# A change to a kernel

A Trainium2 kernel in raw Bass. Each change is traced through the code before it is run; then its result is given, and at the end why.

## The inputs

From the reference program:

~~~python
D_MODEL = 1024
BATCH = 1
SEQ = 1024
DEPTH = 1
DEC_BATCH = 8
DEC_SEQ = 8
PAST_LEN = 2048
PAGE_SIZE = 128
HEAD_DIM = 64
MIX_WIDTH = D_MODEL
ATT_HEADS = MIX_WIDTH // (2 * HEAD_DIM)
ATT_KV_HEADS = ATT_HEADS // 4
ATT_GROUP = ATT_HEADS // ATT_KV_HEADS
WINDOW = 128
ATT_BLOCK = WINDOW
ATT_Q = ATT_HEADS * HEAD_DIM
ATT_KV = ATT_KV_HEADS * HEAD_DIM
DN_HEADS = 8
DN_DK = HEAD_DIM
DN_DV = HEAD_DIM
DN_WIDTH = DN_HEADS * DN_DV
DN_QKV = 2 * DN_HEADS * DN_DK + DN_WIDTH
CONV_W = 4
DN_CHUNK = 64
IN_WIDTH = ATT_Q + 2 * ATT_KV + DN_QKV + DN_WIDTH + 2 * DN_HEADS
N_KEYS = 128
N_EXPERTS = N_KEYS * N_KEYS
PEER_HEADS = 8
PEER_QDIM = 256
PEER_TOPK = 16
PEER_BLOCK = 256
PLE_DIM = 256
EPS = 1e-6
kernel_name = 'hymba_swa_gdn_peer_step'
~~~

The reference program's inputs, by name, type and shape:

~~~text
x_prompt: float32 [1, 1024, 1024]
x_sample: float32 [8, 8, 1024]
p_prompt: float32 [1, 1, 1024, 256]
p_sample: float32 [1, 8, 8, 256]
cache_swa_k: float32 [1, 8, 128, 2, 64]
cache_swa_v: float32 [1, 8, 128, 2, 64]
state_conv: float32 [1, 8, 3, 1536]
state_delta: float32 [1, 8, 8, 64, 64]
norm_mix: float32 [1, 1024]
w_in: float32 [1, 1024, 2832]
conv_w: float32 [1, 4, 1536]
attn_sinks: float32 [1, 8]
dn_a_log: float32 [1, 8]
dn_dt_bias: float32 [1, 8]
dn_norm: float32 [1, 64]
w_out: float32 [1, 1024, 1024]
norm_ffn: float32 [1, 1024]
peer_wq: float32 [1, 1024, 2048]
peer_keys1: float32 [1, 8, 128, 128]
peer_keys2: float32 [1, 8, 128, 128]
peer_u: float32 [1, 16384, 1024]
peer_v: float32 [1, 16384, 1024]
norm_ple: float32 [1, 1024]
ple_in: float32 [1, 256, 1024]
ple_gate: float32 [1, 1024, 1024]
norm_final: float32 [1024]
~~~

## The kernel

This version passes the check below. Parts that the changes do not touch are left out, as marked.

~~~python
import concourse.bass as bass
from concourse import mybir
from contextlib import ExitStack
F32 = mybir.dt.float32
I32 = mybir.dt.int32
U32 = mybir.dt.uint32
ALU = mybir.AluOpType
ACT = mybir.ActivationFunctionType
AXX = mybir.AxisListType.X
P = 128
D = 1024
KD = D // P
SEQ = 1024
TILES = SEQ // P
DB, DS = 8, 8
NS = DB * DS
ALLT = TILES + 1
# ... lines 18 to 22 left out
DQKV = 3 * DH * HD
CB = DQKV // P
TAPS = 4
C_K, C_V, C_DN = 512, 640, 768
C_Z = C_DN + DQKV
C_AB = C_Z + DH * HD
INW = C_AB + 2 * DH
NK = 128
NEXP = NK * NK
PH, TOPK = 8, 16
SLOTS = PH * TOPK
# ... lines 34 to 40 left out
def mixer_block(nc, sems, a, out, h_rows):
    with ExitStack() as ctx:
        def sb(name, shape, dt=F32):
            return ctx.enter_context(nc.sbuf_tensor(name, shape, dt))
        def sem(name):
            return sems.enter_context(nc.semaphore("mixer_" + name))
        bank = [ctx.enter_context(nc.psum_tensor(f"mbank{b}", [P, 512], F32)) for b in range(8)]
        w_in = sb("w_in_sb", [P, KD, INW])
        w_flat = w_in[:, :, :].rearrange("p k n -> p (k n)")
        w_out = sb("w_out_sb", [P, KD, D])
        ident = sb("m_ident", [P, P])
# ... lines 52 to 69 left out
        one = sb("m_one", [P, 1])
# ... lines 71 to 73 left out
        aT = sb("aT_sb", [P, KD, P])
        attT = sb("att_T", [P, 4, P])
        cin = sb("cin_sb", [P, CB, TAPS - 1 + P])
# ... lines 77 to 89 left out
        rows = sb("dn_rows", [P, 6, 512])
# ... lines 91 to 115 left out
        at = [0]
# ... lines 117 to 147 left out
        def _(sp):
            sp.dma_start(x[:, :], a["x_prompt"][0, 0:P, :]).then_inc(s["x_in"], 16)
            wv = a["w_in"][0].rearrange("(k p) n -> p k n", p=P)
            for k in range(KD):
                sp.dma_start(w_in[:, k, C_DN:C_Z], wv[:, k, C_DN:C_Z]).then_inc(s["w_dn_in"], 16)
            sp.dma_start(w_in[:, :, C_Z:INW], wv[:, :, C_Z:INW]).then_inc(s["w_in_in"], 16)
# ... lines 154 to 158 left out
            sp.dma_start(w_in[:, :, C_K:C_DN], wv[:, :, C_K:C_DN]).then_inc(s["w_in_in"], 16)
# ... lines 160 to 165 left out
            def tile(i):
                sp.wait_ge(s["gram_ps"], i + 1)
                sp.sem_inc(s["sp_passed"], 1)
                sp.dma_start(x_res[:, :], a["x_prompt"][0, bass.ds(i * P, P), :]).then_inc(s["xres_in"], 16)
            def store(i):
                sp.wait_ge(s["h_ready"], i + 1)
                sp.sem_inc(s["sp_passed"], 1)
                sp.dma_start(h_rows[bass.ds(i * P, P), :], h[:, :]).then_inc(s["h_out"], 16)
            def next_x(i):
                sp.dma_start(x[:, :], a["x_prompt"][0, bass.ds(i * P + P, P), :]).then_inc(s["x_in"], 16)
# ... lines 176 to 178 left out
            with sp.Fori(1, TILES - 1) as i:
                store(i - 1)
                sp.wait_ge(s["h_out"], 16 * i)
                sp.sem_inc(s["sp_passed"], 1)
# ... lines 183 to 188 left out
            sp.wait_ge(s["h_out"], 16 * TILES)
# ... lines 190 to 194 left out
            sp.dma_start(x[0:NS, :], a["x_sample"].rearrange("b t d -> (b t) d")).then_inc(s["x_in"], 16)
# ... lines 196 to 216 left out
            sp.dma_start(x_res[0:NS, :], a["x_sample"].rearrange("b t d -> (b t) d")).then_inc(s["xres_in"], 16)
            sp.wait_ge(s["supd_done"], DB)
            for b in range(DB):
                for hh in range(DH):
# ... lines 221 to 228 stand in the diff
        @block.gpsimd
        def _(pool):
            g = nc.gpsimd
            g.memset(eps[:, :], EPS)
            g.memset(one[:, :], 1.0)
            g.memset(ident[:, :], 0.0)
            g.memset(cin[:, :, 0:TAPS - 1], 0.0)
# ... lines 236 to 238 left out
            g.affine_select(out=ident[:, :], in_=ident[:, :], compare_op=ALU.not_equal, fill=1.0,
                            base=0, pattern=[[-1, P]], channel_multiplier=1)
            pool.drain()
            pool.sem_inc(s["consts"], 1)
# ... lines 243 to 279 left out
            g.tensor_tensor(tri8[:, :], tri[:, 0:NS], same8[:, :], ALU.mult)
# ... lines 281 to 295 left out
            pool.sem_inc(s["consts"], 1)
# ... lines 297 to 301 left out
            pool.sem_inc(s["over_clear"], 1)
        @block.tensor
        def _(pe):
# ... lines 305 to 348 left out
            def front(i):
                x_T(i, P)
                pe.wait_ge(s["w_dn_in"], 16 * KD)
# ... lines 352 to 382 left out
            def tile(i, r, sampled, ahead, before):
# ... lines 384 to 537 left out
                else:
                    for c in range(PAIRS):
                        m = t.matmul(bank[1][:, c * P:(c + 1) * P], rows[0:r, 5, c * P:(c + 1) * P],
# ... lines 541 to 547 left out
                for c in range(4):
                    m = t.transpose(bank[5][:, c * P:c * P + r], dn[0:r, c * P:(c + 1) * P], ident[0:r, 0:r])
# ... lines 550 to 552 left out
            def sampled_attention():
                pe.wait_ge(s["cache_in"], 32)
                for b in range(DB):
                    m = t.transpose(bank[1 + b // 4][:, (b % 4) * P:(b % 4 + 1) * P], kc[:, b, :], ident[:, :])
# ... lines 557 to 568 left out
                for n in range(2 * DB):
                    t.transpose(bank[1][:, n * 32:(n + 1) * 32], ssc[0:32, n, 0:WIN], ident[0:32, 0:32])
                    m = t.transpose(bank[2][0:DS, n * 32:(n + 1) * 32], ssc[0:32, n, WIN:SKEYS], ident[0:32, 0:32])
# ... lines 572 to 586 left out
            pe.wait_ge(s["w_out_in"], 16 * 9)
            tile(0, P, False, True, False)
            with pe.Fori(1, TILES - 1) as i:
                tile(i, P, False, True, True)
# ... lines 591 to 600 stand in the diff
            out_products(TILES, NS)
        @block.scalar
        def _(act):
            ac = nc.scalar
# ... lines 605 to 611 left out
            with nc.allow_non_contiguous_dma(reason="small weights onto the partitions"):
                act.dma_start(g_mix[:, :], a["norm_mix"][0].rearrange("(k p) -> p k", p=P)).then_inc(s["const_in"], 16)
                for j in range(TAPS):
# ... lines 615 to 620 left out
            act.wait_ge(s["const_in"], 16 * (6 + 1 + TAPS + AH))
# ... lines 622 to 624 left out
            def x_rms(i, r):
                act.wait_ge(s["x_in"], 16 * (i + 1))
                ac.activation(aT[0:r, :, :].rearrange("p k t -> p (k t)"), x[0:r, :], ACT.Square, accum_out=st[0:r, 0:1])
                act.drain()
                ac.activation(st[0:r, 1:2], st[0:r, 0:1], ACT.Sqrt, scale=1.0 / D, bias=eps[0:r, :]).then_inc(s["rms"], 1)
            def conv_in(i, r, sampled, b):
                act.wait_ge(s["dqkv_ps"], 3 * i + b + 1)
                if sampled:
                    src = bank[6 + b % 2][:, :].rearrange("p (c t) -> p c t", c=4)[:, :, 0:r].rearrange("p c (q t) -> p c q t", t=DS)
                    for c in range(4):
                        dst = cin[:, b * 4 + c, 0:DB * 11].rearrange("p (q t) -> p q t", t=11)[:, :, 3:11]
                        m = ac.activation(dst, src[:, c], ACT.Copy)
                else:
                    m = ac.activation(cin[:, b * 4:b * 4 + 4, 3:3 + P],
                                      bank[6 + b % 2][:, :].rearrange("p (c t) -> p c t", c=4), ACT.Copy)
                m.then_inc(s["cin_ready"], 1)
            def queries(i, r, sampled):
                act.wait_ge(s["q_ps"], i + 1)
                if sampled:
                    for p in range(GRP):
                        m = ac.activation(qT_s[:, :, p, :], bank[2][:, p * P:p * P + NS].rearrange("p (b t) -> p b t", b=DB), ACT.Copy, scale=HD ** -0.5)
                else:
                    m = ac.activation(qT[:, :, 0:r], bank[2][:, :].rearrange("p (c t) -> p c t", c=GRP)[:, :, 0:r], ACT.Copy, scale=HD ** -0.5)
                m.then_inc(s["q_sb"], 1)
            def keys_values(i, r, sampled):
# ... lines 650 to 654 left out
                ac.activation(kv[0:r, :, :], bank[3][0:r, 0:256].rearrange("p (c t) -> p c t", c=2), ACT.Copy).then_inc(s["kv_sb"], 1)
# ... lines 656 to 673 left out
            def tile(i, r, sampled, ahead):
# ... lines 675 to 716 left out
                if not sampled:
# ... lines 718 to 721 left out
                    ac.activation(dist[:, 0:WIN], dist_old[:, :], ACT.Copy).then_inc(s["att_sb"], 1)
# ... lines 723 to 733 left out
                if not sampled:
                    act.wait_ge(s["y1_ps"], i + 1)
                    ac.activation(y1[0:r, :], bank[6][0:r, :], ACT.Copy).then_inc(s["y1_sb"], 1)
                    act.wait_ge(s["ty_ps"], i + 1)
                    ac.activation(ty[0:r, :], bank[7][0:r, :], ACT.Copy).then_inc(s["ty_sb"], 1)
# ... lines 739 to 743 left out
                ac.activation(rn[0:r, 1, 0:DH], rn[0:r, 0, 0:DH], ACT.Sqrt, scale=1.0 / HD, bias=eps[0:r, :]).then_inc(s["orms"], 1)
# ... lines 745 to 747 left out
                if sampled:
# ... lines 749 to 757 left out
                    ac.activation(spTn[0:DS, :, :], bank[2][0:DS, :].rearrange("p (n r) -> p n r", r=32), ACT.Copy).then_inc(s["pT_sb"], 1)
# ... lines 759 to 763 left out
                if not sampled and not ahead:
                    act.wait_ge(s["h_out"], 16 * i)
                act.wait_ge(s["dnT_ps"], i + 1)
                ac.activation(dnT[:, :, 0:r], bank[5][:, :].rearrange("p (c t) -> p c t", c=4)[:, :, 0:r], ACT.Copy).then_inc(s["dnT_sb"], 1)
# ... lines 768 to 783 left out
            front(TILES, NS, True)
            tile(TILES, NS, True, False)
        @block.vector
        def _(dve):
# ... lines 788 to 794 left out
            dve.wait_ge(s["const_in"], 16 * (6 + 1 + TAPS + AH))
# ... lines 796 to 800 left out
            def x_T(i, r):
                dve.wait_ge(s["xT_ps"], i + 1)
                for b in range(2):
                    m = v.tensor_tensor(aT[:, 4 * b:4 * b + 4, 0:r], bank[6 + b][:, :].rearrange("p (k t) -> p k t", k=4)[:, :, 0:r],
                                        bc(g_mix[:, 4 * b:4 * b + 4], r), ALU.mult)
                m.then_inc(s["aT_ready"], 1)
            def conv(i, sampled, b, taps):
                if taps[0] == 0:
                    dve.wait_ge(s["cin_ready"], 3 * i + b + 1)
                for j in taps:
                    for c in range(4 * b, 4 * b + 4):
                        if sampled:
                            src = cin[:, c, 0:DB * 11].rearrange("p (q t) -> p q t", t=11)[:, :, j:j + DS]
                            dst = cacc[:, c, 0:NS].rearrange("p (q t) -> p q t", t=DS)
                        else:
                            src, dst = cin[:, c, j:j + P], cacc[:, c, :]
                        if j == 0:
                            m = v.tensor_scalar(dst, src, cw[:, j, c:c + 1], None, ALU.mult)
                        else:
                            m = v.scalar_tensor_tensor(dst, src, cw[:, j, c:c + 1], dst, ALU.mult, ALU.add)
                    if j < TAPS - 1:
                        dve.drain()
                if b == 2 and taps[-1] == TAPS - 1:
                    m.then_inc(s["conv_done"], 1)
                    if not sampled:
                        dve.drain()
                        v.tensor_copy(cin[:, :, 0:TAPS - 1], cin[:, :, P:P + TAPS - 1])
            def front(i, r, sampled):
                x_norm(i, r)
                x_T(i, r)
                if sampled:
# ... lines 832 to 845 stand in the diff
                v.tensor_tensor(gt[0:r, 0, :], ab_raw[0:r, 0:DH], dtb[0:r, :], ALU.add)
                dve.drain()
                v.tensor_scalar(gt[0:r, 1, :], gt[0:r, 0, :], -1.0, None, ALU.mult)
                dve.drain()
# ... lines 850 to 852 left out
                v.tensor_scalar(gt[0:r, 3, :], gt[0:r, 3, :], 1.0, None, ALU.add)
                dve.drain()
                v.tensor_tensor(gt[0:r, 0, :], gt[0:r, 0, :], gt[0:r, 2, :], ALU.add)
# ... lines 856 to 863 left out
                if not sampled:
                    dve.wait_ge(s["score_ps"], i + 1)
                    for hh in range(AH):
                        m = v.scalar_tensor_tensor(sc[:, hh, :], dist[:, :], SLOPE[hh],
                                                   bank[hh // 2][:, (hh % 2) * 256:(hh % 2 + 1) * 256], ALU.mult, ALU.add)
# ... lines 869 to 877 left out
                v.tensor_reduce(rn[0:r, 0, :], hd(sq[0:r, :]), AXX, ALU.add).then_inc(s["ssq_done"], 1)
# ... lines 879 to 893 left out
                if not sampled:
                    dve.wait_ge(s["prob_done"], i + 1)
                    v.tensor_tensor(am[:, 5, :], am[:, 4, :], am[:, 3, :], ALU.add)
# ... lines 897 to 989 left out
                if sampled:
                    for b in range(DB):
                        if b >= 2:
                            dve.wait_ge(s["supd_ps"], b - 1)
                        v.tensor_scalar(ktm[0:r, b % 2, :], rows[0:r, 5, :], seq_of[0:r, b:b + 1], None, ALU.mult).then_inc(s["ktm_ready"], 1)
# ... lines 995 to 998 left out
                v.tensor_reduce(rn[0:r, 0, 0:DH], hd(sq[0:r, 0:512]), AXX, ALU.add).then_inc(s["ossq"], 1)
# ... lines 1000 to 1019 left out
            def state_update(b):
# ... lines 1021 to 1027 left out
                v.tensor_tensor(s2s[:, b, :, :], s2s[:, b, :, :], s2n[:, :, :], ALU.add).then_inc(s["supd_done"], 1)
                dve.drain()
            def sampled_softmax():
                dve.wait_ge(s["score_ps"], TILES + 1)
                for n in range(2 * DB):
                    v.scalar_tensor_tensor(ssc[0:32, n, :], dist_s[:, :], slope_s[:, n % 2:n % 2 + 1],
                                           bank[1 + 3 * (n % 2) + n // 6][0:32, (n // 2 % 3) * SKEYS:(n // 2 % 3 + 1) * SKEYS], ALU.mult, ALU.add)
# ... lines 1035 to 1044 left out
                v.tensor_reduce(sm[0:32, 4, :], ssc[0:32, :, :], AXX, ALU.add)
                dve.drain()
                v.tensor_tensor(sm[0:32, 5, :], sm[0:32, 4, :], sm[0:32, 3, :], ALU.add)
# ... lines 1048 to 1055 left out
            with dve.Fori(1, TILES - 1) as i:
                tile(i, P, False, True, True)
            tile(TILES - 1, P, False, False, True)
            for n in range(2):
                residual(TILES - 1, P, n)
# ... lines 1061 to 1067 stand in the diff
    ON_PE = (0, 1, 2, 3, 4, 5, 7, 9, 11, 13)
    PB = PLE // P
    NPE = len(ON_PE)
    with ExitStack() as ctx:
        def sb(name, shape, dt=F32):
            return ctx.enter_context(nc.sbuf_tensor(name, shape, dt))
        def sem(name):
            return sems.enter_context(nc.semaphore("peer_" + name))
        bank = [ctx.enter_context(nc.psum_tensor(f"pbank{b}", [P, 512], F32)) for b in range(8)]
        wq = sb("wq_sb", [P, KD, PH * 2 * P])
        keysT = sb("keysT_sb", [P, 16, P])
        ident = sb("p_ident", [P, P])
        g_ffn = sb("g_ffn_sb", [P, D])
# ... lines 1081 to 1084 left out
        h_cur = sb("h_cur", [P, D])
        c_cur = sb("c_cur", [P, D])
        st = sb("p_stats", [P, 4])
        gst = sb("gate_stats", [P, 8])
        wg = sb("ple_gate_sb", [P, KD, D])
        wi = sb("ple_in_sb", [P, PB, D])
        g_ple = sb("g_ple_sb", [P, KD])
# ... lines 1092 to 1094 left out
        cT = sb("cT_sb", [P, KD, P])
# ... lines 1096 to 1112 left out
        sc_all = sb("gate_raw", [P, SLOTS])
        gate = sb("gates", [P, SLOTS])
        idx = sb("expert_all", [P, ALLT * SLOTS], I32)
        gs = sb("gate_sum", [P, 2, PH])
        stage = [sb(f"idx_stage{k}", [P, RING], I32) for k in range(2)]
        rows = sb("expert_rows", [P, RING, D])
        keys = rows[:, 0:2, :].rearrange("p k d -> p (k d)").rearrange("p (n d) -> p n d", n=16)
        dot16 = sb("dots_here", [P, STEP])
        dots = sb("dots", [P, SLOTS])
        wgt = sb("weights", [P, SLOTS])
# ... lines 1123 to 1128 stand in the diff
                 "en_ready enT_ps enT_sb pT_sb gate_ps sig_done sum_ready rms2 y_ready y_out").split()
        s = {n: sem(n) for n in names}
        got = [sem(f"row_in{k}") for k in range(RING)]
# ... lines 1132 to 1137 stand in the diff
            return out["y_p"][0, bass.ds(i * P, P), :]
        @block.sync
        def _(sp):
            sp.dma_start(keys[:, 0:16:2, :], a["peer_keys1"][0].rearrange("h n d -> n h d")).then_inc(s["k_in"], 16)
            sp.dma_start(keys[:, 1:16:2, :], a["peer_keys2"][0].rearrange("h n d -> n h d")).then_inc(s["k_in"], 16)
            sp.dma_start(g_ffn[:, :], a["norm_ffn"].to_broadcast([P, D])).then_inc(s["k_in"], 16)
            sp.dma_start(c_nxt[:, :], h_rows[0:P, :]).then_inc(s["c_in"], 16)
# ... lines 1145 to 1147 left out
            sp.dma_start(h_cur[:, :], h_rows[0:P, :]).then_inc(s["h_in"], 16)
            sp.dma_start(ple[:, :], a["p_prompt"][0, 0, 0:P, :]).then_inc(s["p_in"], 16)
            sp.wait_ge(s["cur_ready"], 1)
            sp.dma_start(c_nxt[:, :], h_rows[P:2 * P, :]).then_inc(s["c_in"], 16)
# ... lines 1152 to 1154 left out
            for k in range(KD):
# ... lines 1156 to 1158 left out
            sp.dma_start(c_nxt[:, :], h_rows[2 * P:3 * P, :]).then_inc(s["c_in"], 16)
            def gate_io(i, y_dst, p_src, r):
# ... lines 1161 to 1163 left out
                sp.dma_start(h_cur[:, :], h_rows[bass.ds(i * P + P, P), :]).then_inc(s["h_in"], 16)
                sp.wait_ge(s["y_ready"], i + 1)
                sp.dma_start(y_dst, y).then_inc(s["y_out"], 16)
            with sp.Fori(1, TILES - 1) as i:
                gate_io(i - 1, y_rows(i - 1), a["p_prompt"][0, 0, bass.ds(i * P, P), :], P)
                sp.wait_ge(s["cur_ready"], i + 2)
                sp.dma_start(c_nxt[:, :], h_rows[bass.ds(i * P + 2 * P, P), :]).then_inc(s["c_in"], 16)
            gate_io(TILES - 2, y_rows(TILES - 2), a["p_prompt"][0, 0, SEQ - P:SEQ, :], P)
            gate_io(TILES - 1, y_rows(TILES - 1), a["p_sample"][0].rearrange("b t d -> (b t) d"), NS)
            sp.wait_ge(s["y_ready"], ALLT)
            sp.dma_start(out["y_s"].rearrange("b t d -> (b t) d"), y[0:NS, :]).then_inc(s["y_out"], 16)
            sp.wait_ge(s["y_out"], 16 * ALLT)
        @block.gpsimd
        def _(pool):
            g = nc.gpsimd
            g.memset(eps[:, :], EPS)
            g.memset(zero[:, :], 0.0)
            g.memset(ident[:, :], 0.0)
            g.iota(iota_i[:, :], pattern=[[1, TOPK]], base=0, channel_multiplier=0)
            pool.drain()
            g.affine_select(out=ident[:, :], in_=ident[:, :], compare_op=ALU.not_equal, fill=1.0,
# ... lines 1185 to 1212 stand in the diff
            pe.wait_ge(s["p_consts"], 1)
            pe.wait_ge(s["k_in"], 48)
            for n in range(16):
                m = t.transpose(bank[n // 4][:, (n % 4) * P:(n % 4 + 1) * P], keys[:, n, :], ident[:, :])
            m.then_inc(s["keysT_ps"], 1)
            pe.wait_ge(s["keysT_sb"], 1)
            def scores(i, first=False):
                pe.wait_ge(s["c_ready"], i + 1)
                for k in range(KD):
                    m = t.transpose(bank[6 + k // 4][:, (k % 4) * P:(k % 4 + 1) * P], c_nxt[:, k * P:(k + 1) * P], ident[:, :])
                m.then_inc(s["cT_ps"], 1)
                pe.wait_ge(s["cT_sb"], i + 1)
                for b in range(4):
                    if first and b % 2 == 0:
                        pe.wait_ge(s[f"wq_in{b // 2}"], 16)
                    for c in range(4):
                        n = b * 4 + c
                        for k in range(KD):
                            m = t.matmul(bank[4 + b % 2][:, c * P:(c + 1) * P], wq[:, k, n * P:(n + 1) * P], cT[:, k, :],
                                         start=(k == 0), stop=(k == KD - 1))
                    m.then_inc(s["q_ps"], 1)
                    if b == 0:
                        continue
                    pe.wait_ge(s["q_sb"], 4 * i + b)
                pe.wait_ge(s["q_sb"], 4 * i + 4)
# ... lines 1238 to 1259 stand in the diff
                pe.wait_ge(s["p_in"], 16 * i + 16)
                if r < P:
                    pe.sem_inc(s["pe_passed"], 1)
                for k in range(KD):
                    t.transpose(bank[4 + k // 4][:, (k % 4) * P:(k % 4) * P + r], en[0:r, k * P:(k + 1) * P], ident[0:r, 0:r])
                for k in range(PB):
                    m = t.transpose(bank[6][:, k * P:k * P + r], ple[0:r, k * P:(k + 1) * P], ident[0:r, 0:r])
# ... lines 1267 to 1269 left out
                pe.wait_ge(s["wg_in"], 16 * (KD + 1))
                for n in range(2):
                    for k in range(KD):
                        t.matmul(bank[n][0:r, :], cT[:, k, 0:r], wg[:, k, n * 512:(n + 1) * 512], start=(k == 0), stop=(k == KD - 1))
                for n in range(2):
                    for k in range(PB):
                        m = t.matmul(bank[2 + n][0:r, :], pleT[:, k, 0:r], wi[:, k, n * 512:(n + 1) * 512], start=(k == 0), stop=(k == PB - 1))
# ... lines 1277 to 1291 stand in the diff
            ac = nc.scalar
            act.wait_ge(s["p_consts"], 1)
            act.wait_ge(s["keysT_ps"], 1)
            for b in range(4):
                m = ac.activation(keysT[:, 4 * b:4 * b + 4, :], bank[b][:, :].rearrange("p (c t) -> p c t", c=4), ACT.Copy)
            m.then_inc(s["keysT_sb"], 1)
            def rms(i):
                act.wait_ge(s["c_in"], 16 * i + 16)
                ac.activation(en, c_nxt[:, :], ACT.Square, accum_out=st[:, 0:1])
                act.drain()
                ac.activation(st[:, 1:2], st[:, 0:1], ACT.Sqrt, scale=1.0 / D, bias=eps[:, :]).then_inc(s["rms"], 1)
            def tokens_T(i):
                act.wait_ge(s["cT_ps"], i + 1)
                for b in range(2):
                    m = ac.activation(cT[:, 4 * b:4 * b + 4, :], bank[6 + b][:, :].rearrange("p (c t) -> p c t", c=4), ACT.Copy)
                m.then_inc(s["cT_sb"], 1)
            def queries(i):
                for b in range(4):
                    act.wait_ge(s["q_ps"], 4 * i + b + 1)
                    ac.activation(qT[:, 4 * b:4 * b + 4, :], bank[4 + b % 2][:, :].rearrange("p (c t) -> p c t", c=4), ACT.Copy).then_inc(s["q_sb"], 1)
            def scores(i):
                act.wait_ge(s["s_ps"], i + 1)
                for b in range(4):
                    m = ac.activation(sco[:, 4 * b:4 * b + 4, :], bank[4 + b][:, :].rearrange("p (c t) -> p c t", c=4), ACT.Copy)
                m.then_inc(s["s_sb"], 1)
            def gate_rms(i, r):
                act.wait_ge(s["cur_free"], i + 1)
                ac.activation(en[0:r, :], h_cur[0:r, :], ACT.Square, accum_out=gst[0:r, 0:1])
                act.drain()
                ac.activation(gst[0:r, 1:2], gst[0:r, 0:1], ACT.Sqrt, scale=1.0 / D, bias=eps[0:r, :]).then_inc(s["gate_rms"], 1)
            def gate_sigmoid(i, r):
                act.wait_ge(s["enT_ps"], i + 1)
                ac.activation(pleT[:, :, 0:r], bank[6][:, 0:PLE].rearrange("p (k t) -> p k t", k=PB)[:, :, 0:r], ACT.Copy).then_inc(s["pT_sb"], 1)
# ... lines 1325 to 1328 left out
            def last_rms(i, r):
                act.wait_ge(s["sum_ready"], i + 1)
                ac.activation(en[0:r, :], y[0:r, :], ACT.Square, accum_out=gst[0:r, 3:4])
                act.drain()
                ac.activation(gst[0:r, 4:5], gst[0:r, 3:4], ACT.Sqrt, scale=1.0 / D, bias=eps[0:r, :]).then_inc(s["rms2"], 1)
            def take_over(i):
                ac.activation(c_cur[:, :], c_nxt[:, :], ACT.Copy).then_inc(s["cur_ready"], 1)
# ... lines 1336 to 1353 stand in the diff
            scores(0)
            take_over(0)
            rms(1)
            tokens_T(1)
# ... lines 1358 to 1366 stand in the diff
                gate_rms(i - 1, P)
                gate_sigmoid(i - 1, P)
                tokens_T(i + 1)
                last_rms(i - 1, P)
# ... lines 1371 to 1385 stand in the diff
            last_rms(TILES, NS)
        @block.vector
        def _(dve):
            v = nc.vector
            dve.wait_ge(s["p_consts"], 1)
            dve.wait_ge(s["k_in"], 48)
            def norm(i):
# ... lines 1393 to 1395 left out
                v.scalar_tensor_tensor(c_nxt[:, :], c_nxt[:, :], st[:, 2:3], g_ffn[:, :], ALU.mult, ALU.mult).then_inc(s["c_ready"], 1)
            def best(i, j):
                v.tensor_copy(sst[:, :, :], sco[:, bass.ds(j * 2, 2), :])
# ... lines 1399 to 1411 left out
                v.tensor_tensor(cand[:, :, :], v1[:, 0, :].rearrange("p (a o) -> p a o", o=1).to_broadcast([P, TOPK, TOPK]),
                                v1[:, 1, :].rearrange("p (o b) -> p o b", o=1).to_broadcast([P, TOPK, TOPK]), ALU.add)
# ... lines 1414 to 1438 left out
                v.tensor_reduce(e12[:, :, :], eq[:, :, :, :], AXX, ALU.add)
                dve.drain()
                v.scalar_tensor_tensor(idx[:, bass.ds(i * SLOTS + j * TOPK, TOPK)], e12[:, 0, :], float(NK), e12[:, 1, :],
                                       ALU.mult, ALU.add).then_inc(s["idx_ready"], 1)
                v.tensor_scalar(sc_all[:, bass.ds(j * TOPK, TOPK)], sc16[:, :], sc16[:, 0:1], None, ALU.subtract)
                dve.drain()
            def gates(i):
                dve.wait_ge(s["gate_exp"], i + 1)
                by_head = sc_all[:, :].rearrange("p (h k) -> p h k", k=TOPK)
                v.tensor_reduce(gs[:, 0, :], by_head, AXX, ALU.add)
                dve.drain()
                v.reciprocal(gs[:, 1, :], gs[:, 0, :])
                dve.drain()
                v.tensor_tensor(gate[:, :].rearrange("p (h k) -> p h k", k=TOPK), by_head,
                                gs[:, 1, :].rearrange("p (h o) -> p h o", o=1).to_broadcast([P, PH, TOPK]), ALU.mult)
                dve.drain()
# ... lines 1455 to 1472 stand in the diff
                dve.drain()
                v.tensor_scalar(en[0:r, :], h_cur[0:r, :], gst[0:r, 2:3], None, ALU.mult).then_inc(s["en_ready"], 1)
            def gate_T(i, r):
# ... lines 1476 to 1480 left out
            def gate_sum(i, r):
# ... lines 1482 to 1485 left out
                v.tensor_tensor(y[0:r, :], y[0:r, :], h_cur[0:r, :], ALU.add).then_inc(s["sum_ready"], 1)
            def last_norm(i, r):
                dve.wait_ge(s["rms2"], i + 1)
# ... lines 1489 to 1532 stand in the diff
                        dve.drain()
# ... lines 1534 to 1556 stand in the diff
            last_norm(TILES, NS)
def program(nc, a, out):
    h_rows = nc.dram_tensor("h_after_mixer", [ALLT * P, D], F32).ap()
    with ExitStack() as sems:
        mixer_block(nc, sems, a, out, h_rows)
        peer_block(nc, sems, a, out, h_rows)
_INS = ['x_prompt', 'x_sample', 'p_prompt', 'p_sample', 'cache_swa_k', 'cache_swa_v', 'state_conv', 'state_delta',
        'norm_mix', 'w_in', 'conv_w', 'attn_sinks', 'dn_a_log', 'dn_dt_bias', 'dn_norm', 'w_out', 'norm_ffn',
        'peer_wq', 'peer_keys1', 'peer_keys2', 'peer_u', 'peer_v', 'norm_ple', 'ple_in', 'ple_gate', 'norm_final']
_OUTS = [('y_p', (1, SEQ, D)), ('y_s', (DB, DS, D)), ('k_p', (1, 1, WIN, KVH, HD)), ('v_p', (1, 1, WIN, KVH, HD)),
         ('c_p', (1, 1, TAPS - 1, DQKV)), ('s_p', (1, 1, DH, HD, HD)), ('k_s', (1, DB, WIN, KVH, HD)),
         ('v_s', (1, DB, WIN, KVH, HD)), ('c_s', (1, DB, TAPS - 1, DQKV)), ('s_s', (1, DB, DH, HD, HD))]
# ... lines 1569 to 1589 left out
~~~

## The check

Each version is built for the chip and then run in the instruction-level simulator with its race detector on. The run must end, and the outputs must be finite and agree with the reference within bounds. A version can fail by a data race, a semaphore race, a deadlock, NaN or inf, wrong values, a read of memory that it has not written, or a refusal by the build. The simulator fills memory that was never written with NaN and refuses most reads of bytes that still belong to an earlier tile.

## Change 1, to the kernel above

~~~diff
--- before.py
+++ after.py
@@ -221,8 +221,9 @@
                     q, c = divmod(hh, 2)
                     sp.dma_start(out["s_s"][0, b, hh], s2s[c * HD:(c + 1) * HD, b, q, c * HD:(c + 1) * HD]).then_inc(s["out_done"], 16)
             sp.wait_ge(s["h_ready"], TILES + 1)
-            sp.dma_start(h_rows[SEQ:SEQ + P, :], h[:, :]).then_inc(s["h_out"], 16)
-            sp.wait_ge(s["h_out"], 16 * (TILES + 1))
+            for n in range(P // NS):
+                sp.dma_start(h_rows[SEQ + n * NS:SEQ + (n + 1) * NS, :], h[0:NS, :]).then_inc(s["h_out"], 16)
+            sp.wait_ge(s["h_out"], 16 * (TILES + P // NS))
             sp.wait_ge(s["state_out"], 16 * (2 + DH))
             sp.wait_ge(s["out_done"], 16 * (2 + 2 * DB + DB * DH))
             sp.wait_ge(s["crow_out"], 16 * DB)
@@ -591,10 +592,8 @@
             tile(TILES - 1, P, False, False, True)
             out_products(TILES - 1, P)
             pe.wait_ge(s["h_ready"], TILES)
-            for b in range(3):
-                for k in range(KD):
-                    m = t.matmul(bank[b][0:3, :], aT[:, k, P - TAPS + 1:P], w_in[:, k, C_DN + b * 512:C_DN + (b + 1) * 512],
-                                 start=(k == 0), stop=(k == KD - 1))
+            for c in range(CB):
+                m = t.transpose(bank[c // 4][0:3, (c % 4) * P:(c % 4 + 1) * P], cin[:, c, P:P + TAPS - 1], ident[:, :])
             m.then_inc(s["conv_ps"], 1)
             front_sampled(TILES, NS)
             tile(TILES, NS, True, False, False)
@@ -832,14 +831,12 @@
                     dve.wait_ge(s["stc_sb"], 1)
                 for b in range(3):
                     conv(i, sampled, b, range(TAPS))
-            def residual(i, r, n, sampled=False):
+            def residual(i, r, n):
                 dve.wait_ge(s["proj_ps"], 2 * i + n + 1)
                 if n == 0:
                     dve.wait_ge(s["xres_in"], 16 * (i + 1))
                 m = v.tensor_tensor(h[0:r, n * 512:(n + 1) * 512], x_res[0:r, n * 512:(n + 1) * 512], bank[2 + n][0:r, :], ALU.add)
                 if n == 1:
-                    if sampled:
-                        m = v.memset(h[r:P, :], 0.0)
                     m.then_inc(s["h_ready"], 1)
             def tile(i, r, sampled, ahead, before):
                 dve.wait_ge(s["kv_sb"], i + 1)
@@ -1061,7 +1058,7 @@
             front(TILES, NS, True)
             tile(TILES, NS, True, False, False)
             for n in range(2):
-                residual(TILES, NS, n, sampled=True)
+                residual(TILES, NS, n)
 def peer_block(nc, sems, a, out, h_rows):
     RING = 8
     STEP = 16
@@ -1123,6 +1120,8 @@
         w16 = sb("weights_here", [P, STEP])
         diag = sb("weight_diag", [P, NPE, P])
         zero = sb("p_zero", [P, P])
+        fold = sb("p_fold", [P, NS])
+        HALF = SLOTS // 2
         names = ("p_consts wq_in0 wq_in1 keysT_ps keysT_sb c_in h_in p_in wg_in g_in rms c_ready cT_ps cT_sb q_ps q_sb "
                  "s_ps s_sb idx_ready gate_sub gate_exp dots_ready gelu_done cur_free cur_ready k_in "
                  "passed staged diag_ready w_ready act_passed pe_passed dve_passed vacc_ps vacc_free gate_rms "
@@ -1132,6 +1131,8 @@
         used = [sem(f"row_used{k}") for k in range(RING)]
         def turn(i, part, j, half):
             return (i * 2 + part) * (SLOTS // RING) + j * (STEP // RING) + half
+        def turn_last(i, part, j, half):
+            return TILES * 2 * (SLOTS // RING) + part * (HALF // RING) + j * (STEP // RING) + half
         u_tab, v_tab = a["peer_u"][0], a["peer_v"][0]
         block = ctx.enter_context(nc.Block())
         def y_rows(i):
@@ -1185,28 +1186,41 @@
                             base=0, pattern=[[-1, P]], channel_multiplier=1)
             g.tensor_copy(iota16[:, :], iota_i[:, :])
             pool.drain()
+            g.tensor_tensor(fold[:, :], ident[:, 0:NS], ident[:, NS:P], ALU.add)
+            pool.drain()
             pool.sem_inc(s["p_consts"], 1)
             pool.sem_inc(s["vacc_free"], 1)
             for k in range(RING):
                 pool.sem_inc(used[k], 1)
-            def gathers(i, part, r, table):
+            def gather_step(i, part, j, half, table, at):
+                pool.wait_ge(s["staged"], at(i, part, j, half) + 1)
+                for k in range(RING):
+                    pool.wait_ge(used[k], at(i, part, j, half) + 1)
+                    pool.sem_inc(s["passed"], 1)
+                    g.indirect_dma_start(rows[:, k, :], None, table,
+                                         bass.IndirectOffsetOnAxis(ap=stage[half][:, k:k + 1], axis=0)).then_inc(got[k], 16)
+            def gathers(i, part, table):
                 with pool.Fori(0, SLOTS // STEP) as j:
                     pool.wait_ge(s["idx_ready"], PH * i + j + 1)
                     pool.sem_inc(s["passed"], 1)
                     for half in range(2):
                         g.tensor_copy(stage[half][:, :], idx[:, bass.ds(i * SLOTS + j * STEP + half * RING, RING)]).then_inc(s["staged"], 1)
-                        pool.wait_ge(s["staged"], turn(i, part, j, half) + 1)
-                        for k in range(RING):
-                            pool.wait_ge(used[k], turn(i, part, j, half) + 1)
-                            pool.sem_inc(s["passed"], 1)
-                            g.indirect_dma_start(rows[0:r, k, :], None, table,
-                                                 bass.IndirectOffsetOnAxis(ap=stage[half][0:r, k:k + 1], axis=0)).then_inc(got[k], 16)
+                        gather_step(i, part, j, half, table, turn)
+            def gathers_last(part, table):
+                with pool.Fori(0, HALF // STEP) as j:
+                    for half in range(2):
+                        for n in range(2):
+                            m = g.tensor_copy(stage[half][n * NS:(n + 1) * NS, :],
+                                              idx[n * NS:(n + 1) * NS, bass.ds(TILES * SLOTS + n * HALF + j * STEP + half * RING, RING)])
+                        m.then_inc(s["staged"], 1)
+                        gather_step(TILES, part, j, half, table, turn_last)
             pool.wait_ge(s["keysT_ps"], 1)
             with pool.Fori(0, TILES) as i:
-                gathers(i, 0, P, u_tab)
-                gathers(i, 1, P, v_tab)
-            gathers(TILES, 0, NS, u_tab)
-            gathers(TILES, 1, NS, v_tab)
+                gathers(i, 0, u_tab)
+                gathers(i, 1, v_tab)
+            pool.wait_ge(s["idx_ready"], PH * ALLT)
+            gathers_last(0, u_tab)
+            gathers_last(1, v_tab)
         @block.tensor
         def _(pe):
             t = nc.tensor
@@ -1238,22 +1252,24 @@
                 for n in range(16):
                     m = t.matmul(bank[4 + n // 4][:, (n % 4) * P:(n % 4 + 1) * P], qT[:, n, :], keysT[:, n, :], start=True, stop=True)
                 m.then_inc(s["s_ps"], 1)
-            def accumulate(i, r):
+            def accumulate(i, last):
+                r, at, steps = (NS, turn_last, HALF // STEP) if last else (P, turn, SLOTS // STEP)
                 pe.wait_ge(s["vacc_free"], i + 1)
                 for n in range(2):
-                    t.matmul(bank[n][0:r, :], zero[0:r, 0:r], g_ffn[0:r, n * 512:(n + 1) * 512], start=True, stop=False)
-                with pe.Fori(0, SLOTS // STEP) as j:
+                    t.matmul(bank[n][0:r, :], zero[:, 0:r], g_ffn[:, n * 512:(n + 1) * 512], start=True, stop=False)
+                with pe.Fori(0, steps) as j:
                     for n, k in enumerate(ON_PE):
                         pe.wait_ge(s["diag_ready"], (i * (SLOTS // STEP) + j) * NPE + n + 1)
-                        pe.wait_ge(got[k % RING], 16 * (turn(i, 1, j, k // RING) + 1))
-                        if r < P:
-                            pe.sem_inc(s["pe_passed"], 1)
+                        pe.wait_ge(got[k % RING], 16 * (at(i, 1, j, k // RING) + 1))
                         for c in range(2):
-                            m = t.matmul(bank[c][0:r, :], diag[0:r, n, 0:r], rows[0:r, k % RING, c * 512:(c + 1) * 512],
+                            m = t.matmul(bank[c][0:r, :], diag[:, n, 0:r], rows[:, k % RING, c * 512:(c + 1) * 512],
                                          start=False, stop=False)
                         m.then_inc(used[k % RING], 1)
+                if last:
+                    pe.wait_ge(s["gate_sub"], ALLT + 1)
                 for n in range(2):
-                    m = t.matmul(bank[n][0:r, :], zero[0:r, 0:r], g_ffn[0:r, n * 512:(n + 1) * 512], start=False, stop=True)
+                    lhs, rhs = (fold, h_cur) if last else (zero, g_ffn)
+                    m = t.matmul(bank[n][0:r, :], lhs[:, 0:r], rhs[:, n * 512:(n + 1) * 512], start=False, stop=True)
                 m.then_inc(s["vacc_ps"], 1)
             def gate_products(i, r):
                 pe.wait_ge(s["en_ready"], i + 1)
@@ -1277,15 +1293,15 @@
                 m.then_inc(s["gate_ps"], 1)
             scores(0, first=True)
             scores(1)
-            accumulate(0, P)
+            accumulate(0, False)
             with pe.Fori(1, TILES) as i:
                 gate_products(i - 1, P)
                 scores(i + 1)
                 pe.wait_ge(s["sig_done"], i)
-                accumulate(i, P)
+                accumulate(i, False)
             gate_products(TILES - 1, P)
             pe.wait_ge(s["sig_done"], TILES)
-            accumulate(TILES, NS)
+            accumulate(TILES, True)
             gate_products(TILES, NS)
         @block.scalar
         def _(act):
@@ -1336,18 +1352,19 @@
             def gates(i):
                 act.wait_ge(s["gate_sub"], i + 1)
                 ac.activation(sc_all[:, :], sc_all[:, :], ACT.Exp).then_inc(s["gate_exp"], 1)
-            def diagonals(i, r):
+            def diagonals(i, last):
+                r, at, steps = (NS, turn_last, HALF // STEP) if last else (P, turn, SLOTS // STEP)
                 act.wait_ge(s["w_ready"], i + 1)
                 act.sem_inc(s["act_passed"], 1)
-                with act.Fori(0, SLOTS // STEP) as j:
+                with act.Fori(0, steps) as j:
                     for n, k in enumerate(ON_PE):
-                        act.wait_ge(used[k % RING], turn(i, 1, j, k // RING))
+                        act.wait_ge(used[k % RING], at(i, 1, j, k // RING))
                         act.sem_inc(s["act_passed"], 1)
-                        ac.activation(diag[0:r, n, 0:r], ident[0:r, 0:r], ACT.Copy,
-                                      scale=wgt[0:r, bass.ds(j * STEP + k, 1)]).then_inc(s["diag_ready"], 1)
-            def weights(i, r):
+                        ac.activation(diag[:, n, 0:r], (fold if last else ident)[:, :], ACT.Copy,
+                                      scale=wgt[:, bass.ds(j * STEP + k, 1)]).then_inc(s["diag_ready"], 1)
+            def weights(i, n):
                 act.wait_ge(s["dots_ready"], i + 1)
-                ac.activation(wgt[0:r, :], dots[0:r, :], ACT.Gelu).then_inc(s["gelu_done"], 1)
+                ac.activation(wgt[:, 0:n], dots[:, 0:n], ACT.Gelu).then_inc(s["gelu_done"], 1)
             rms(0)
             tokens_T(0)
             queries(0)
@@ -1358,9 +1375,9 @@
             queries(1)
             gates(0)
             scores(1)
-            weights(0, P)
+            weights(0, SLOTS)
             take_over(1)
-            diagonals(0, P)
+            diagonals(0, False)
             gates(1)
             with act.Fori(1, TILES) as i:
                 rms(i + 1)
@@ -1371,15 +1388,15 @@
                 act.wait_ge(s["y_out"], 16 * i)
                 queries(i + 1)
                 scores(i + 1)
-                weights(i, P)
+                weights(i, SLOTS)
                 take_over(i + 1)
-                diagonals(i, P)
+                diagonals(i, False)
                 gates(i + 1)
             gate_rms(TILES - 1, P)
             gate_sigmoid(TILES - 1, P)
             last_rms(TILES - 1, P)
-            weights(TILES, NS)
-            diagonals(TILES, NS)
+            weights(TILES, HALF)
+            diagonals(TILES, True)
             gate_rms(TILES, NS)
             act.wait_ge(s["y_out"], 16 * TILES)
             gate_sigmoid(TILES, NS)
@@ -1455,18 +1472,18 @@
             norm(0)
             dve.wait_ge(s["s_sb"], 1)
             best(0, 0)
-            def dots_of(i, r, j):
+            def dots_of(i, j, at=turn):
                 for k in range(STEP):
-                    dve.wait_ge(got[k % RING], 16 * (turn(i, 0, j, k // RING) + 1))
-                    v.tensor_tensor_reduce(out=rows[0:r, k % RING, :], in0=rows[0:r, k % RING, :], in1=c_cur[0:r, :], scale=1.0,
+                    dve.wait_ge(got[k % RING], 16 * (at(i, 0, j, k // RING) + 1))
+                    v.tensor_tensor_reduce(out=rows[:, k % RING, :], in0=rows[:, k % RING, :], in1=c_cur[:, :], scale=1.0,
                                            scalar=0.0, op0=ALU.mult, op1=ALU.add,
-                                           accum_out=dot16[0:r, k:k + 1]).then_inc(used[k % RING], 1)
-                dve.drain()
-                v.tensor_copy(dots[0:r, bass.ds(j * STEP, STEP)], dot16[0:r, :])
-                dve.drain()
-            def dot_products(i, r, steps):
+                                           accum_out=dot16[:, k:k + 1]).then_inc(used[k % RING], 1)
+                dve.drain()
+                v.tensor_copy(dots[:, bass.ds(j * STEP, STEP)], dot16[:, :])
+                dve.drain()
+            def dot_products(i, steps, at=turn):
                 with dve.Fori(*steps) as j:
-                    dots_of(i, r, j)
+                    dots_of(i, j, at)
             def gate_norm(i, r):
                 dve.wait_ge(s["gate_rms"], i + 1)
                 v.reciprocal(gst[0:r, 2:3], gst[0:r, 1:2])
@@ -1489,44 +1506,54 @@
                 v.reciprocal(gst[0:r, 5:6], gst[0:r, 4:5])
                 dve.drain()
                 v.scalar_tensor_tensor(y[0:r, :], y[0:r, :], gst[0:r, 5:6], g_fin[0:r, :], ALU.mult, ALU.mult).then_inc(s["y_ready"], 1)
-            def tile(i, r, first, last):
+            def tile(i, first, last):
                 dve.wait_ge(s["cur_ready"], i + 1)
                 dve.sem_inc(s["dve_passed"], 1)
                 if first:
                     def head(j):
                         best(0, j)
-                        dots_of(i, r, j - 1)
+                        dots_of(i, j - 1)
                     head(1)
                     norm(i + 1)
                     with dve.Fori(2, PH) as j:
                         head(j)
                     dve.sem_inc(s["gate_sub"], 1)
-                    dot_products(i, r, (PH - 1, PH))
+                    dot_products(i, (PH - 1, PH))
                     gates(i)
                 else:
-                    dot_products(i, r, (0, 1))
+                    at, steps = (turn_last, HALF // STEP) if last else (turn, SLOTS // STEP)
+                    dot_products(i, (0, 1), at)
                     gates(i)
                     gate_norm(i - 1, P)
-                    dot_products(i, r, (1, 2))
+                    dot_products(i, (1, 2), at)
                     gate_T(i - 1, P)
                     if not last:
                         norm(i + 1)
-                    dot_products(i, r, (2, 4))
+                    dot_products(i, (2, steps // 2 + 1), at)
                     gate_sum(i - 1, P)
-                    dot_products(i, r, (4, 5))
+                    dot_products(i, (steps // 2 + 1, steps), at)
                     last_norm(i - 1, P)
-                    dot_products(i, r, (5, SLOTS // STEP))
                 dve.sem_inc(s["dots_ready"], 1)
                 dve.wait_ge(s["gelu_done"], i + 1)
-                v.tensor_tensor(wgt[0:r, :], wgt[0:r, :], gate[0:r, :], ALU.mult).then_inc(s["w_ready"], 1)
+                if last:
+                    for n in range(2):
+                        q = slice(n * NS, (n + 1) * NS)
+                        m = v.tensor_tensor(wgt[q, 0:HALF], wgt[q, 0:HALF], gate[q, n * HALF:(n + 1) * HALF], ALU.mult)
+                    m.then_inc(s["w_ready"], 1)
+                else:
+                    v.tensor_tensor(wgt[:, :], wgt[:, :], gate[:, :], ALU.mult).then_inc(s["w_ready"], 1)
                 dve.drain()
                 if not last:
                     dve.wait_ge(s["s_sb"], i + 2)
                     dve.sem_inc(s["dve_passed"], 1)
                 dve.wait_ge(s["h_in"], 16 * i + 16)
                 dve.sem_inc(s["dve_passed"], 1)
-                with dve.Fori(0, SLOTS // STEP) as j:
-                    v.tensor_copy(w16[0:r, :], wgt[0:r, bass.ds(j * STEP, STEP)])
+                if last:
+                    v.memset(h_cur[NS:P, :], 0.0)
+                    dve.drain()
+                at, steps = (turn_last, HALF // STEP) if last else (turn, SLOTS // STEP)
+                with dve.Fori(0, steps) as j:
+                    v.tensor_copy(w16[:, :], wgt[:, bass.ds(j * STEP, STEP)])
                     if not last:
                         best(i + 1, j)
                     else:
@@ -1534,23 +1561,26 @@
                     for k in range(STEP):
                         if k in ON_PE:
                             continue
-                        dve.wait_ge(got[k % RING], 16 * (turn(i, 1, j, k // RING) + 1))
-                        v.scalar_tensor_tensor(h_cur[0:r, :], rows[0:r, k % RING, :], w16[0:r, k:k + 1], h_cur[0:r, :],
+                        dve.wait_ge(got[k % RING], 16 * (at(i, 1, j, k // RING) + 1))
+                        v.scalar_tensor_tensor(h_cur[:, :], rows[:, k % RING, :], w16[:, k:k + 1], h_cur[:, :],
                                                ALU.mult, ALU.add).then_inc(used[k % RING], 1)
                         dve.drain()
-                if not last:
-                    dve.sem_inc(s["gate_sub"], 1)
+                dve.sem_inc(s["gate_sub"], 1)
                 dve.wait_ge(s["vacc_ps"], i + 1)
                 for n in range(2):
-                    m = v.tensor_tensor(h_cur[0:r, n * 512:(n + 1) * 512], h_cur[0:r, n * 512:(n + 1) * 512], bank[n][0:r, :], ALU.add)
+                    cols = slice(n * 512, (n + 1) * 512)
+                    if last:
+                        m = v.tensor_copy(h_cur[0:NS, cols], bank[n][0:NS, :])
+                    else:
+                        m = v.tensor_tensor(h_cur[:, cols], h_cur[:, cols], bank[n][:, :], ALU.add)
                 m.then_inc(s["vacc_free"], 1)
                 dve.drain()
                 dve.sem_inc(s["cur_free"], 1)
-            tile(0, P, True, False)
+            tile(0, True, False)
             dve.wait_ge(s["g_in"], 32)
             with dve.Fori(1, TILES) as i:
-                tile(i, P, False, False)
-            tile(TILES, NS, False, True)
+                tile(i, False, False)
+            tile(TILES, False, True)
             gate_norm(TILES, NS)
             gate_T(TILES, NS)
             gate_sum(TILES, NS)
~~~

### Trace

1. Hunks in order.
- Mixer SP: `h[0:NS]` stored twice into `h_rows[SEQ:SEQ+128]`; `h_out` target 16*(8+2)=160.
- Mixer PE: the conv tail comes from transposes of `cin` into banks 0 to 2, replacing 24 matmuls.
- Mixer DVE: `residual` loses the memset of `h[64:128]`.
- Peer: new `fold` [128,64], `HALF`=64, `turn_last`.
- Pool: builds `fold`; adds `gather_step`, `gathers_last`; waits `idx_ready`.
- PE `accumulate`: K=128, a fold product of `h_cur`, a wait on `gate_sub`.
- ACT: `diagonals` and `weights` on all partitions.
- DVE: dots on all partitions, reordered tail of the previous tile, split weights, memset of `h_cur[64:128]`, an extra `gate_sub`, a final copy from PSUM.

2. Store of the sampled rows. n=0 writes rows 1024..1087, n=1 rows 1088..1151, both from `h[0:64]` after `h_ready` 9. Eight earlier stores give 128, so 160 needs both DMAs in full; sharing one semaphore matters only for an intermediate value, and none is used here. Removing the memset leaves `h[64:128]` stale, but the printed final store reads only 0:64. `m` in `residual` for n=1 is the add, so `h_ready` still rises. Token rows 64..127 now duplicate rows 0..63.

3. Conv tail. Does `cin` still hold tile 7's raw inputs? `conv_in` writes `cin[..., 3:131]`, so columns 128..130 are tokens 125..127. Tile 7's `conv_in` is the last prompt write of those columns, since tile 7 has `ahead` False. The sampled writes cover `cin[:, c, 0:88]`, disjoint from 128..130. PE waits `h_ready` 8; DVE reached that only after `cin_ready` 3*7+3, so the ACT writes are ordered before the read.

4. Shapes: input [128,3], identity [128,128], output [3,128] at bank c//4, column (c%4)*128. c=0 goes to bank 0 column 0, c=5 to bank 1 column 128, c=11 to bank 2 column 384; channel order c*128+p equals the old b*512 order. Bank 2 was read by the residual before `h_ready`, and that wait stays. The transposes are fp32, so the 2-byte pairing rule does not arise.

5. `fold`. `ident` is set by `affine_select`, then `pool.drain()` precedes `g.tensor_tensor(fold...)`, another drain, then `p_consts`. ACT waits `p_consts` at its start, as does PE. fold[p,q]=1 for p=q and p=q+64. Growth is 256 bytes per partition.

6. Turn counts. turn(7,1,7,1)=15*16+15=255. `turn_last` gives 256 at part 0, j=0, half 0; 263 at j=3, half 1; 264..271 for part 1. The sequence is gapless, so `staged` ≥ at+1, `used` ≥ at+1 and `got` ≥ 16*(at+1) keep their meaning. `used[k]` starts at 1 and is t+2 after turn t is consumed. Turn 256 rewrites `stage[0]`, last read by gather 254; turn 255 waited `used` ≥ 256 for every k, meaning turn 254's rows were consumed, so that DMA has ended.

7. Staging by two Pool copies, only the second incrementing `staged`. Cores 0 to 3 do the first, 4 to 7 the second; could the increment come before cores 0 to 3 have written? The Trainium skill (GPSIMD Engine Reference) says an instruction completes when all eight cores are done, idle cores sending a dummy request, and a core starts N+1 after finishing its share of N. The second copy's completion therefore follows the first copy's shares. The copies write disjoint partitions.

8. Index content. Partitions 64..127 of tile 8 hold the same indices as 0..63 because the tokens are duplicates; the lower half takes slots 0..63, the upper 64..127. `pool.wait_ge(s["idx_ready"], 72)` equals nine tiles of eight `best` calls. `best(8, j)` runs inside DVE's tile-7 loop, whose rows come from gathers(7,1), already issued earlier on Pool. No cycle there.

9. DVE dots, last tile. Trips: (0,1), (1,2), (2,3), (3,4), covering j=0..3 and `dots[:, 0:64]`. For tiles 1 to 7: (0,1),(1,2),(2,5),(5,8). `c_cur` is copied whole by `take_over`, so partitions 64..127 are finite duplicates. `weights(8, 64)` reads exactly the 64 columns written.

10. Does moving `last_norm` after every dot close a cycle? ACT, at `y_out` ≥ 16*i, waits for `last_norm(i-1)`; the dots that DVE now runs before that need row gathers of part 0 for tile i, the first of them freed by consumers of tile i-1, which ended before DVE passed `vacc_ps`, the later ones by DVE's own dots. `last_norm` needs `rms2`, from `last_rms`, from `sum_ready`, which DVE gives earlier. `tokens_T(i+1)` needs PE scores, which need `norm(i+1)`, before gate_sum in DVE's order. No cycle appears.

11. Weights split: `wgt[q,0:64]` times `gate[q, n*64:...]`, both inputs starting at the same partition, 0 or 64. The second carries `w_ready`; ACT waits it. A drain precedes the `w16` copy, and the `else` branch's `dve.drain()` follows it.

12. Diagonals. `diag[p,n,q]=fold[p,q]*wgt[p,col]`, col at most 3*16+13=61. PE's product over 128 partitions adds both halves into row q. `diag_ready`: i=8, j=0, n=0 needs 641, and earlier tiles gave 640; the last is 680. Reuse of a diag slot at j=1, half 0: ACT waits `used` ≥ 266, reached after turn 264 was consumed, the previous reader. At j=0 the wait is 264, beyond all of tile 7's turns.

13. The removed `pe_passed` in `accumulate` applied only for r<P, with K=64. Contraction is now on all 128 rows, so LDWEIGHTS shares row groups with preceding matmuls; the TensorE page allows pull-ahead on differing row groups or into the background buffer. Both waits, on `diag_ready` and `got`, remain ahead of the matmuls, so no data access lost its wait.

14. `h_cur`. The DMA loads 128 rows; DVE waits `h_in` ≥ 144, zeroes 64:128, drains, then accumulates. Each addition is followed by a drain, then `gate_sub` rises. Count: 1 in the first tile, 1 at the end of each of tiles 0..7 gives 9, the last gives 10. `gates(8)` on ACT needs 9 and PE needs 10, so neither is met early. PE adds `fold.T @ h_cur` = lower + upper rows, with the residual counted once because the upper was zeroed.

15. The final copy writes `h_cur[0:64]` after `vacc_ps` 9, which PE gives after reading `h_cur`: the write-after-read closes. PE needs DVE's `gate_sub` before DVE waits `vacc_ps`, so the order is not circular. Bank 0/1 reads follow the same semaphore. `cur_free` follows a drain, and the tail reads only rows 0:64.

16. Weighing: no fault was reached. The riskiest new access is PE's read of `h_cur` in the closing matmul, closed by `pe.wait_ge(s["gate_sub"], ALLT + 1)` with the count of 10. Residual doubt lies in unprinted aliases and in the split Pool copy. The forecast is that the version passes.

Verdict before the run: it passes the check (chance of passing: 83 in 100).

### Result

The version failed with a data race.

~~~text
RaceCondition: Serialization hazard (Pool instruction with Q7 core 4 reading SBUF partitions 64-79 then Pool instruction with Q7 core 0 reading SBUF partitions 64-79): the earlier instruction completes at semaphore $237 >= 4096 and engine Pool has only waited for $237 >= 4080 when the current instruction issues; two Q7 cores both reading, or both writing, the same 16 SBUF partitions at the same time can corrupt data and hang the Pool engine (seen on trn2 hardware). Make the Pool engine wait for the earlier instruction's completion before it issues the current one.
Earlier instruction:
I-4207 :  PL DMACopy out=[dt.float32@expert_rows_set:[[8192, 128], [1, 1024]]] in=[dt.float32@in_peer_v_dram_set:[[1024, 16384], [1, 1024]], dt.int32@idx_stage1_set:[[8, 128], [1, 1]], R[Pool_last_index_4205]] queue=qPoolDynamic mode=Copy oob_is_err=True cce_op=AluOpType.bypass single_packet=False ant_dge_precooked=False  update:S[peer_row_in0]+=16
Current instruction:
I-4262 :  PL TensorCopy out=[dt.int32@idx_stage0_set+512:[[8, 64], [1, 8]]] in=[dt.int32@expert_all_set:R[Pool_tmp_4267][[1152, 64], [1, 8]]]  update:S[peer_staged]++1
~~~

## Trying a fix

The earlier line is tile 7's last `stage[1]` gather for k=0, turn 255, complete when `got[0]` reaches 16*256 = 4096; Pool's knowledge stops at 16*255 = 4080. That gather reads 128 index partitions, core 4 taking 64-79. The current line is the change's n=1 copy for turn 256: `idx` into `stage[0]` at element 64*8 = 512, 64 partitions. Q7 cores count from the operand's start partition, so core 0 reads 64-79, not core 4 as step 7 supposed. Each later n=1 copy repeats this. A repair can supply slots 64 to 127 to the upper partitions without a Pool operand starting at 64. Waiting for gathers before every such copy would also do; one Vector copy within `idx` removes the mismatch itself and lets Pool stage all 128 partitions. `fold` already starts at partition 0.

~~~diff
--- before.py
+++ after.py
@@ -1210,8 +1210,5 @@
                 with pool.Fori(0, HALF // STEP) as j:
                     for half in range(2):
-                        for n in range(2):
-                            m = g.tensor_copy(stage[half][n * NS:(n + 1) * NS, :],
-                                              idx[n * NS:(n + 1) * NS, bass.ds(TILES * SLOTS + n * HALF + j * STEP + half * RING, RING)])
-                        m.then_inc(s["staged"], 1)
+                        g.tensor_copy(stage[half][:, :], idx[:, bass.ds(TILES * SLOTS + j * STEP + half * RING, RING)]).then_inc(s["staged"], 1)
                         gather_step(TILES, part, j, half, table, turn_last)
             pool.wait_ge(s["keysT_ps"], 1)
@@ -1219,5 +1216,5 @@
                 gathers(i, 0, u_tab)
                 gathers(i, 1, v_tab)
-            pool.wait_ge(s["idx_ready"], PH * ALLT)
+            pool.wait_ge(s["idx_ready"], PH * ALLT + 1)
             gathers_last(0, u_tab)
             gathers_last(1, v_tab)
@@ -1581,4 +1578,6 @@
             with dve.Fori(1, TILES) as i:
                 tile(i, False, False)
+            v.tensor_copy(idx[NS:P, TILES * SLOTS:TILES * SLOTS + HALF],
+                          idx[NS:P, TILES * SLOTS + HALF:ALLT * SLOTS]).then_inc(s["idx_ready"], 1)
             tile(TILES, False, True)
             gate_norm(TILES, NS)
~~~

Every staging copy now spans partitions 0 to 127, so each core meets its own partitions. The Vector copy follows `best(8, 7)` and its drains, touches only tile 8's columns, and moves indices below 16384 exactly. It raises `idx_ready` to 73, which Pool awaits; tile 7 needs only gathers already issued, so no cycle appears. No space is added. The main risk is a second fault in the last tile, such as its fold, that the first race hid. Chance of passing: 86 in 100.

The patched version passed the check.

The pass confirms that the message's pair is gone: no printed staging copy starts at partition 64 any more. The patch cures the fault and keeps the two-half split. It gives up an overlap: Pool's staging for tile 8 now waits until the Vector engine has ended tile 7, where 72 came within its last loop. The run tested the hunks only together, and the patched version was not run on a chip.

## Why change 1 failed

The rule comes from the message: two Q7 cores must not both read, or both write, the same 16 partitions at once, even in different buffers. Before the change, the printed staging copies and gathers started at partition 0, so each core kept its own 16 partitions and needed no such wait.

A chip can be harmed: the message reports corruption and hangs on trn2. The Trainium skill (GPSIMD Engine Reference) says consecutive Pool instructions are no barrier between cores.

The trace in hindsight. Step 7 took cores from absolute partitions: "Cores 0 to 3 do the first, 4 to 7 the second." Both half copies run on cores 0 to 3. The step's point about the `staged` increment survives, since each core finishes its first share before its second.

The step compared the two copies only with each other, never with the gather still in flight. Step 6 already had the count that shows the gap: `used` ≥ 256 at turn 255 proves that turn 254 ended, and says nothing of turn 255. It asked only who last read `stage[0]`, so gather 255 on `stage[1]` was never tested. The printed slice `stage[half][n * NS:(n + 1) * NS, :]`, beside gathers using `stage[half][:, k:k + 1]`, showed the changed start.

Step 16 named the split copy as a doubt but gave no mechanism.

To carry over. When a change gives a Pool compute instruction another start partition, by a split or otherwise, recount its Q7 cores from that start. Then check that Pool has waited for every earlier Pool instruction, indirect DMAs included, in which another core reads the 16 partitions that this one reads, or writes the 16 that this one writes, even in a different buffer.
